# A change to a kernel

A Trainium2 kernel in raw Bass. Each change is traced through the code before it is run; then its result is given, and at the end why.

## The inputs

From the reference program:

~~~python
D_MODEL = 2048
BATCH = 1
SEQ = 256
DEPTH = 1
MIX_WIDTH = D_MODEL
MLA_WIDTH = D_MODEL // 2
HGRN_WIDTH = MIX_WIDTH - MLA_WIDTH
MLA_HEADS = 8
MLA_V_DIM = MLA_WIDTH // MLA_HEADS
MLA_NOPE_DIM = 128
MLA_ROPE_DIM = 64
MLA_Q_RANK = D_MODEL // 4
MLA_KV_RANK = D_MODEL // 8
ROPE_BASE = 10000.0
Q_BLOCK = 128
HGRN_HEADS = 8
HGRN_KEY_DIM = 128
HGRN_VAL_DIM = HGRN_WIDTH // HGRN_HEADS
HGRN_QK_WIDTH = HGRN_HEADS * HGRN_KEY_DIM
HGRN_CHUNK = 64
D_FF = 4 * D_MODEL
NORM_EPS = 1e-6
N_MOD = 6
IN_WIDTH = MLA_Q_RANK + MLA_KV_RANK + MLA_ROPE_DIM + 3 * HGRN_QK_WIDTH + 2 * HGRN_WIDTH
GRID_W = 64
WIN_R = 8
WIN_C = 16
ATTN_HEADS = 8
HEAD_DIM = 128
D_ATTN = ATTN_HEADS * HEAD_DIM
D_CONV = D_MODEL // 2
CONV_WIDTH = 31
CONV_PAD = CONV_WIDTH // 2
D_FF_2 = -(-8 * D_MODEL // (3 * 256)) * 256
EPS = 1e-6
IN_SPLITS = [D_ATTN, D_ATTN, D_ATTN, D_CONV, D_CONV, D_MODEL, D_MODEL]
N_IN = sum(IN_SPLITS)
_drawn_inputs = setup_inputs
def setup_inputs(seed=0):
    out = dict(first_inputs(seed))
    for name, value in second_inputs(seed + 1).items():
        if name != "x":
            out[name + "_2"] = value
    return out
def setup_inputs(seed=0):
    import zlib
    import numpy as np
    out = dict(_drawn_inputs(seed))
    spreads = {}
    factors = {'post_mix_g': 2.77,
     'pre_mlp_g': 2.831,
     'post_mlp_g': 2.819,
     'q_norm_g': 8.0,
     'kv_norm_g': 5.683,
     'hgrn_norm_g': 12.739,
     'hgrn_lb_logits_fwd': 3.093,
     'hgrn_lb_logits_bwd': 3.414,
     'rpb_2': 2.677,
     'conv_ln_b_2': 3.74,
     'b_dw_2': 2.782}
    for name, (base, spread) in spreads.items():
        noise = np.random.default_rng([zlib.crc32(name.encode()), seed]).standard_normal(out[name].shape)
        drawn = base * np.exp(spread * noise) if base else spread * noise
        out[name] = __import__('jax').numpy.asarray(drawn.astype(out[name].dtype))
    for name, factor in factors.items():
        out[name] = (out[name] * factor).astype(out[name].dtype)
    return out
~~~

## The kernel

This version passes the check below. Parts that the changes do not touch are left out, as marked.

~~~python
from contextlib import ExitStack
import numpy as np
import concourse.bass as bass
from concourse import mybir
F32 = mybir.dt.float32
F32R = mybir.dt.float32r
I32 = mybir.dt.int32
U8 = mybir.dt.uint8
ALU = mybir.AluOpType
ACT = mybir.ActivationFunctionType
AX = mybir.AxisListType
P = 128
T = 256
D = 2048
DT = D // P
HEADS = 8
KT = 4
CW = 256
NK = 2
NW = 512
SLOTS = 4
# ... lines 22 to 25 left out
EPS = 1e-6
Q_RANK, KV_RANK, ROPE = 512, 256, 64
D_FF, D_FF2 = 8192, 5632
N_MOD = 6
# ... lines 30 to 34 left out
PAD = TAPS // 2
LEVELS = [1, 2, 4, 8, 16, 32, 64]
N_STEPS = 2 * len(LEVELS)
ROUND_TAPS = 10, 4, 17
# ... lines 39 to 50 left out
C_IDENT, C_FLIP, C_RT, C_WIN, C_FREQ, C_HEAD = 0, 128, 256, 320, 384, 385
# ... lines 52 to 56 left out
    half = ROPE // 2
# ... lines 58 to 71 left out
        later, earlier = blocks[:, 1].ravel()[None], blocks[:, 0].ravel()[None]
# ... lines 73 to 81 left out
    def __init__(self, w, act, row_tile=0, row_tiles=DT, col0=0, width=CW, tiles=(0, P), out=None,
                 kind="plain", step=CW, tmp=None):
        self.w, self.act, self.row_tile, self.row_tiles = w, act, row_tile, row_tiles
        self.col0, self.width, self.tiles, self.out, self.kind = col0, width, tiles, out, kind
        self.step, self.tmp = step, tmp
        self.by_token = kind.startswith("tokens")
        depth = NK if self.by_token else KT
        self.chunks = [(k, min(depth, row_tiles - k)) for k in range(0, row_tiles, depth)]
class Phase:
    def __init__(self, name, iters, body, side=(), outer=False):
        self.name, self.iters, self.body, self.side = name, iters, body, list(side)
        self.chunks = [(b, k0, kn) for b, (lin, _, _) in enumerate(body) for k0, kn in lin.chunks]
        if outer:
            self.chunks.sort(key=lambda c: c[1])
        self.n_chunks = len(self.chunks)
        self.n_panels = len(body)
        self.slot_uses = [sum(j % SLOTS == s for j in range(self.n_chunks)) for s in range(SLOTS)]
# ... lines 99 to 101 left out
    pieces = 0
    for ph in phases:
        ph.piece0 = pieces
# ... lines 105 to 107 left out
    chunks, uses, panels, extras, halves = 0, list(uses), 0, 0, 0
    last = [None] * SLOTS
    for ph in phases:
        ph.chunk0, ph.use0, ph.panel0, ph.extra0, ph.half0 = chunks, list(uses), panels, extras, halves
        ph.last_before = list(last)
        for s in range(SLOTS):
            uses[s] += ph.slot_uses[s] * ph.iters
        ph.n_extra = sum(EXTRA[lin.kind] for lin, _, _ in ph.body)
# ... lines 116 to 123 left out
def build(nc, d, out):
    ctx = ExitStack()
    with ctx:
# ... lines 127 to 144 left out
        x_tok = place("x_tok", [P, 2, D], F32)
        acts_at = at[0]
        acts = place("acts", [P, DT, 2, T], F32R)
# ... lines 148 to 154 left out
        mods = place("mods", [P, N_MOD * DT], F32)
        gains = place("gains", [P, DT], F32)
        lb = place("lb", [P, 4, HEADS], F32)
        ring = place("ring", [P, 4, T], F32)
# ... lines 159 to 162 left out
        square = ring[:, 0:2, :].rearrange("p k t -> p (k t)")
        gate_col = place("gate_col", [P, DT], F32)
        lat_root = place("lat_root", [P, 2, 2], F32)
        y_sums = place("y_sums", [P, 2, D // NW], F32)
        x_sums = place("x_sums", [P, 2, D // NW], F32)
        y_root = place("y_root", [P, 2], F32)
        x_root = place("x_root", [P, 2], F32)
        big = at[0]
        size_tile = T * 4
        ps = ctx.enter_context(nc.psum_tensor("ps", [P, 8, 512], F32))
        ident = consts[:, C_IDENT:C_IDENT + P]
        v_rows = place("v_rows", [P, V_TILES, P], F32, big + 2 * D * 4)
        masks_i = place("masks_i", [P, 2 * len(LEVELS) * P // 2], I32, big + (2 * D + V_TILES * P) * 4)
        xh_0 = place("xh_0", [P, 2, D], F32, big + 24 * size_tile)
        x_turned = place("x_turned", [P, DT, T], F32, big + 48 * size_tile)
# ... lines 178 to 205 left out
        y_1 = place("y_1", [P, 2, D], F32, acts_at)
        xh_1 = place("xh_1", [P, 2, D], F32, big)
        row_1 = place("row_1", [P, D], F32, big + 16 * size_tile)
        ff_half = D_FF // 2 // P
        ff1 = place("ff1", [P, ff_half, 2, T], F32R, big)
        y_2 = place("y_2", [P, 2, D], F32, big + 2 * ff_half * size_tile)
        row_2 = place("row_2", [P, D], F32, big + (2 * ff_half + DT + 4) * size_tile)
# ... lines 213 to 229 left out
        y_4 = place("y_4", [P, 2, D], F32, acts_at)
# ... lines 231 to 247 left out
        w_or = lin(d["w_out"][0], acts[:, HEADS:], row_tile=HEADS, row_tiles=HEADS, width=NW, step=NW,
                   kind="tokens_add")
# ... lines 250 to 254 left out
        att_o = lin(d["w_attn_o_2"][0], heads_2, row_tiles=8, out=gate2[:, 0:16, :], kind="gated", tmp=tmp2)
        conv_o = lin(d["w_conv_o_2"][0], acts[:, 8:16], row_tiles=8, out=gate2[:, 0:16, :],
                     kind="gated_add", tmp=tmp2)
        out_2 = lin(d["w_out_2"][0], acts, width=NW, step=NW, kind="tokens")
# ... lines 259 to 262 left out
        phases = plan([
            Phase("in_s", 1, [(in_q, 0, 0), (in_kv, 0, 0), (l_v, 0, 0)], outer=True),
            Phase("in_v", 1, [(l_v, 1, 0)], sides(gate_a[0:6], range(1, 7))),
            Phase("uq", 1, [(uq, i, 0) for i in range(HEADS)], sides(gate_a[6:12], range(1, 7))),
            Phase("ukv", 1, [(ukv, i, 0) for i in range(HEADS)], sides(gate_a[12:15], (1, 3, 5))),
            Phase("in_f", 1, [(x, i, 0) for x in (l_f, l_b, l_q) for i in range(4)],
# ... lines 269 to 287 left out
        by_name = {ph.name: ph for ph in phases}
        landed = [sem(f"landed{s}") for s in range(SLOTS)]
        hi_ready = sem("hi_ready")
        lo_ready = sem("lo_ready")
        chunk_used = sem("chunk_used")
        half_ready = sem("half_ready")
        summed = sem("summed")
# ... lines 295 to 301 left out
        def chunk_seq(ph, it, j):
            return ph.chunk0 + it * ph.n_chunks + j
# ... lines 304 to 310 left out
        def panel_seq(ph, it, b):
            return ph.panel0 + it * ph.n_panels + b
# ... lines 313 to 327 left out
        def bank_pair(ph, b):
            return (ph.panel0 + b) % 2
        def summed_all(name):
            ph = by_name[name]
            return ph.panel0 + ph.n_panels * ph.iters
# ... lines 333 to 340 left out
            def __init__(self, sem_, base=0):
                self.sem, self.base = sem_, base
# ... lines 343 to 347 left out
        def count(name, steps):
            if name not in shared:
                shared[name] = [sem(name), 0]
            c = Count(*shared[name])
            shared[name][1] += steps
            return c
        class Split:
            def __init__(self, src, tiles, dst):
                self.src, self.tiles, self.dst = src, tiles, dst
                self.hi = count("split_hi", tiles // 2)
                self.lo = count("split_lo", tiles // 2)
        class Attention:
            def __init__(self, v, v_tok, prob, prob_t, dst, scale, bias=None, lag=1):
                self.dst = dst
                self.lag = lag
                self.v, self.v_tok, self.prob, self.prob_t = v, v_tok, prob, prob_t
                self.scale, self.bias = scale, bias
                self.v_turned = count("att_v_turned", UNITS)
                self.v_moved = count("att_v_moved", 4)
                self.scores = count("att_scores", UNITS)
                self.biased = count("att_biased", UNITS if bias is not None else 0)
                self.maxed = count("att_maxed", 2 * UNITS)
                self.exped = count("att_exped", UNITS)
                self.inverted = count("att_inverted", UNITS)
                self.normed = count("att_normed", UNITS)
                self.turned = count("att_turned", UNITS)
                self.moved = count("att_moved", UNITS)
                self.out = count("att_out", HEADS)
# ... lines 376 to 404 stand in the diff
        s_merged = Split(gate2, DT, acts)
# ... lines 406 to 411 stand in the diff
        const_set, cols_turned, cols_moved, x_parked = map(
            sem, ("const_set", "cols_turned", "cols_moved", "x_parked"))
        x_loads = sem("x_loads")
# ... lines 415 to 437 left out
        def _(sp):
# ... lines 439 to 487 left out
            for ph in phases[1:]:
                for j in range(ph.n_chunks):
# ... lines 490 to 492 left out
                    if ph.name == "w_or" and j == 6:
                        sp.wait_ge(ho_mm, HEADS)
                        load_x()
                if ph.iters > 1:
                    with sp.Fori(1, ph.iters) as it:
                        for j in range(ph.n_chunks):
                            chunk(ph, it, j, False)
# ... lines 500 to 506 stand in the diff
            sp.wait_ge(out_stored, 8 * 16)
        @block.gpsimd
        def _(pool):
            pool.dma_start(masks_i[:, :], d["masks"]).then_inc(late_loads, 16)
            for dst, src in vector_loads(d, v_rows, early=False):
                pool.dma_start(dst, src).then_inc(late_loads, 16)
            pool.dma_start(pos_i[ROPE:P, :],
                           d["positions"][0:1, :].to_broadcast([ROPE, T])).then_inc(pos_landed, 16)
            pool.wait_ge(summed, summed_all("down_1"))
            pool.wait_ge(*t_3.turned(DT))
            for r in range(GRID_ROWS):
                for i in range(GRID_ROWS):
                    src = bass.AP(d["rpb_2"].tensor,
# ... lines 520 to 524 left out
        def _(pe):
            def panel(ph, it, b, first):
# ... lines 527 to 531 left out
                for j in ids:
# ... lines 533 to 537 left out
                    for k in range(kn):
                        kk = k0 + k
                        at_first, at_last = j == ids[0] and k == 0, j == ids[-1] and k == kn - 1
                        for n, c in enumerate(lin_.tiles):
                            hi = w_hi[:, slot, k, c:c + P]
                            lo = w_lo[:, slot, k, c:c + P]
                            bank = 2 * pair + n
                            pe.matmul(ps[:, bank, :], hi, lin_.act[:, kk, :, :], start=at_first,
                                      stop=False, skip_group_check=True)
                            mm = pe.matmul(ps[:, bank, 0:T], lo, lin_.act[:, kk, 0, :], start=False,
# ... lines 548 to 568 stand in the diff
                if ph.name == "in_v":
                    pe.wait_ge(mods_done, BLOCKS)
                else:
# ... lines 572 to 590 stand in the diff
                    mm = pe.matmul(ps[:, 4 + k // 4, (k % 4) * P:(k % 4 + 1) * P],
                                   o.gain[:, k:k + 1].to_broadcast([P, P]), ident, start=True, stop=True)
                mm.then_inc(o.row_mm.sem, 1)
            def relu_tiles(name):
                return lambda k: (extra, by_name[name].extra0 + 3 * (k // 2))
            ready = {
                "uq": lambda k: (lat_lo, 6), "up_0": t_2.lo, "in_c": t_3.lo, "gate_up": t_4.lo,
                "w_oa": att1.lo, "w_or": lambda k: (h_lo, -(-k // 4)), "att_o": att2.lo,
                "conv_o": lambda k: s_conv.lo(k // 2), "out_2": lambda k: s_merged.lo(k // 2),
                "down_0": relu_tiles("up_0"), "down_1": relu_tiles("up_1"),
# ... lines 601 to 861 left out
            def before_up_0():
                pe.wait_ge(side_products, side_all("w_or"))
                pe.wait_ge(*o_1.row_moved(4))
                sum_mods(mod_acc, 2)
                pe.wait_ge(mods_done, 10)
                turn(t_2, range(8))
# ... lines 868 to 872 left out
            def before_in_c():
                turn(t_3, range(8))
# ... lines 875 to 890 left out
            def before_gate_up():
                turn(t_4, range(8))
# ... lines 893 to 913 left out
        def _(act):
            def round_chunk(ph, it, j, first):
                b, _, kn = ph.chunks[j]
                lin_, slot = ph.body[b][0], j % SLOTS
                uses = ph.use0[slot] + it * ph.slot_uses[slot] + j // SLOTS + 1
                act.wait_ge(landed[slot], uses * 16)
                free = freed(ph, it, j, first)
                if free is not None:
                    act.wait_ge(chunk_used, free)
                if lin_.by_token:
                    act.copy(wide[1][:, slot, 0:kn, 0:lin_.width],
                             wide[0][:, slot, 0:kn, 0:lin_.width]).then_inc(hi_ready, 1)
                else:
                    act.copy(w_hi[:, slot, 0:kn, 0:lin_.width],
                             w_raw[:, slot, 0:kn, 0:lin_.width]).then_inc(hi_ready, 1)
            def split(ph, it, b, first, ids):
                for j in ids:
                    round_chunk(ph, it, j, first)
                    if not (first and b == 0 and j < SLOTS):
                        beside(ph, it, j, first)
            def evict(ph, it, b, first):
                lin_ = ph.body[b][0]
                seq = panel_seq(ph, it, b)
                act.wait_ge(chunk_used, chunk_seq(ph, it, chunk_ids(ph, b)[-1]) + 1)
                if lin_.by_token:
                    token_squares(ph, b)
                    return
                pair, n = bank_pair(ph, b), len(lin_.tiles)
                if not (first and ph.panel0 + b < 2):
                    act.wait_ge(summed, seq - 1)
                act.copy(half_sum[:, pair, 0:n, :], ps[:, 2 * pair:2 * pair + n, T:2 * T]).then_inc(half_ready, 1)
                if lin_.kind == "gate":
                    act.wait_ge(summed, seq + 1)
                    if not first:
                        act.wait_ge(extra, extra_seq(ph, it, b))
                    act.activation(gate3[:, :, :], lin_.tmp[:, pair, :, :], ACT.Sigmoid).then_inc(sigmoid_ready, 1)
            def token_squares(ph, b):
# ... lines 951 to 953 left out
                if kind in ("tokens_raw", "tokens_part"):
                    cut = slice(p0 * lin_.step, p0 * lin_.step + lin_.width)
                    o = lin_.out[:, :, cut] if kind == "tokens_raw" else by_tokens[ph.name].y[:, :, cut]
                    if seq:
                        act.wait_ge(summed, seq)
                    act.copy(o, ps[:, bank:bank + 2, 0:lin_.width]).then_inc(summed, 1)
                    if ph.name == "in_s" and b < 2:
                        act.wait_ge(summed, seq + 1)
# ... lines 962 to 967 stand in the diff
                    if b or half:
                        act.wait_ge(*o.squared(2 * b + half))
                    if kind == "tokens":
                        if half == 1:
                            act.wait_ge(*o.weighed(b + 1))
                        src = ps[:, 2 * bank_pair(ph, b) + half, :]
                    else:
                        src = o.y[:, half, b * NW:(b + 1) * NW]
                    act.activation(square, src, ACT.Square,
                                   accum_out=y_sums[:, half, b:b + 1]).then_inc(o.squared.sem, 1)
# ... lines 978 to 984 left out
            def latent_norm():
# ... lines 986 to 988 left out
                for b, (tok, rank) in enumerate(((q_tok, Q_RANK), (kv_tok, KV_RANK))):
                    for half in range(2):
                        act.activation(tok[:, half, 0:rank], tok[:, half, 0:rank], ACT.Identity,
                                       scale=lat_root[:, b, half:half + 1]).then_inc(lat_scaled, 1)
            def latent_high():
                act.wait_ge(lat_turned, 1)
                for k in LATENT_ORDER:
                    src = ps[:, k % 4, k // 4 * T:(k // 4 + 1) * T]
                    if k == 6:
                        act.copy(kr[ROPE:P, :], src[ROPE:P]).then_inc(kr_moved, 1)
                    else:
                        act.activation(lat[:, k, 0, :], src, ACT.Identity, scale=latent_gain(k)).then_inc(lat_hi, 1)
            def keep_row(o):
                for i in range(4):
                    act.wait_ge(*o.row_mm(1))
                    act.copy(o.row[:, i * NW:(i + 1) * NW], ps[:, 4 + i, :]).then_inc(o.row_moved.sem, 1)
            def pieces():
# ... lines 1006 to 1035 stand in the diff
                    act.copy(s.dst[:, k:k + 2, 0, :], s.src[:, k:k + 2, :]).then_inc(s.hi.sem, 1)
            def move_values(tok, turned, moved):
                flat = tok.rearrange("p s h d -> p (s h d)")
                for i in range(4):
                    act.wait_ge(*turned(4 * i + 4))
                    act.copy(flat[:, i * 512:(i + 1) * 512], ps[:, 4 + i, :]).then_inc(moved.sem, 1)
            def attention_step(a, u):
                if u < UNITS:
                    act.wait_ge(*a.maxed(2 * u + 2))
                    if u >= 2:
                        act.wait_ge(*a.turned(u - 1))
                    src = ps[:, 4 + u % 2, 0:T] if a.bias is None else a.prob[:, u % 2, :]
                    act.activation(a.prob[:, u % 2, :], src, ACT.Exp, bias=small[:, u, 1:2],
                                   scale=a.scale if a.bias is None else 1.0,
                                   accum_out=small[:, u, 2:3]).then_inc(a.exped.sem, 1)
# ... lines 1051 to 1146 left out
            def hgrn_step(g):
# ... lines 1148 to 1159 left out
                if g == 24:
                    flat = qb[:].rearrange("p h t -> p (h t)")
                    squared = kf[:].rearrange("p h t -> p (h t)")
                    for i in range(4):
                        cut = slice(i * 512, (i + 1) * 512)
                        act.wait_ge(ho_mm, 2 * i + 2)
                        act.copy(flat[:, cut], ps[:, 4 + i, :]).then_inc(ho_moved, 1)
                        act.wait_ge(ho_moved, i + 1)
                        act.activation(squared[:, cut], flat[:, cut], ACT.Square).then_inc(ho_sq, 1)
                if g == 26:
                    root(rstd_h, ho_stat)
                if g == 29:
                    for i in range(2):
                        heads = slice(4 * i, 4 * i + 4)
                        act.wait_ge(h_out, 2 * i + 2)
# ... lines 1175 to 1193 stand in the diff
            def before_in_g():
                move_values(att2.v_tok[:], att2.v_turned, att2.v_moved)
            def before_conv_o():
                act.wait_ge(ln_norm, HEADS + 1)
                split_tiles(s_conv)
            def before_out_2():
                act.wait_ge(extra, extra_all("conv_o"))
# ... lines 1201 to 1216 stand in the diff
            def link(ins):
                ins.then_inc(dve_chain, 1)
                count[0] += 1
                dve.wait_ge(dve_chain, count[0])
            def remainder(ph, it, j):
                b, _, kn = ph.chunks[j]
                lin_, slot = ph.body[b][0], j % SLOTS
                dve.wait_ge(hi_ready, chunk_seq(ph, it, j) + 1)
                cut = (slice(None), slot, slice(0, kn), slice(0, lin_.width))
                raw, high, low = wide if lin_.by_token else (w_raw, w_hi, w_lo)
                dve.tensor_tensor(low[cut], raw[cut], high[cut].bitcast(F32), ALU.subtract).then_inc(lo_ready, 1)
            def split(ph, it, b, first, ids):
                for j in ids:
                    remainder(ph, it, j)
                    if not (first and b == 0 and j < SLOTS):
                        beside(ph, it, j, first)
# ... lines 1233 to 1294 left out
            def evict(ph, it, b, first):
# ... lines 1296 to 1326 left out
                else:
# ... lines 1328 to 1333 left out
                    hi = lin_.out[:, tiles, 0, :]
                    dve.tensor_scalar(hi, tmp, 1.0, None, ALU.mult).then_inc(extra, 1)
                    dve.wait_ge(extra, ex + 2)
                    dve.tensor_tensor(lin_.out[:, tiles, 1, :], tmp, hi.bitcast(F32), ALU.subtract).then_inc(extra, 1)
            def token_evict(ph, b):
                kind = ph.body[b][0].kind
# ... lines 1340 to 1345 stand in the diff
                    dve.tensor_tensor(o.y[:, :, cut], o.y[:, :, cut], ps[:, bank:bank + 2, :],
                                      ALU.add).then_inc(summed, 1)
                    if b:
                        weigh(o, b - 1)
                else:
                    if b == 0:
                        dve.wait_ge(*o.row_moved(4))
                    dve.tensor_tensor(o.y[:, 1, cut], ps[:, bank + 1, :], o.row[:, cut],
                                      ALU.mult).then_inc(o.weighed.sem, 1)
                    dve.wait_ge(*o.squared(2 * b + 1))
                    dve.tensor_tensor(o.y[:, 0, cut], ps[:, bank, :], o.row[:, cut],
                                      ALU.mult).then_inc(summed, 1)
            def weigh(o, b):
                cut = slice(b * NW, (b + 1) * NW)
                if b == 0:
                    dve.wait_ge(*o.row_moved(4))
                dve.wait_ge(*o.squared(2 * b + 2))
                dve.tensor_tensor(o.y[:, :, cut], o.y[:, :, cut],
                                  o.row[:, cut].rearrange("p (o n) -> p o n", o=1).to_broadcast([P, 2, NW]),
                                  ALU.mult).then_inc(o.weighed.sem, 1)
            def inverse_root(sums, ap, stat, squared):
                dve.wait_ge(*squared(8))
# ... lines 1368 to 1388 stand in the diff
                        n = k - 2
                        dve.wait_ge(*t.hi(n + 1))
                        hi = acts[:, n, 0, :].bitcast(F32)
# ... lines 1392 to 1406 stand in the diff
                dve.wait_ge(*stat(3))
            def latent_norm():
                dve.wait_ge(lat_squared, 4)
                for b, rank in enumerate((Q_RANK, KV_RANK)):
                    dve.tensor_scalar(lat_root[:, b, :], lat_root[:, b, :], 1.0 / rank, EPS, ALU.mult,
                                      ALU.add).then_inc(lat_stat, 1)
                dve.wait_ge(lat_stat, 3)
                dve.reciprocal(lat_root[:, :, :], lat_root[:, :, :]).then_inc(lat_stat, 1)
# ... lines 1415 to 1421 left out
            def scale_gain(name, scale):
                link(dve.scalar_tensor_tensor(gains[:, :], mods[:, scale * DT:(scale + 1) * DT], 1.0,
                                              column(name, 0, DT), ALU.add, ALU.mult))
# ... lines 1425 to 1498 left out
            def take_mods(groups, before, bank=4):
                dve.wait_ge(mod_mm, before + groups)
                at_ = 8 * before
                dve.tensor_tensor(mods[:, at_:at_ + 8 * groups], ps[:, bank, 0:8 * groups],
                                  column("b_mod", at_, 8 * groups), ALU.add).then_inc(mods_done, groups)
                dve.wait_ge(mods_done, before + groups)
# ... lines 1505 to 1671 left out
            def rope(i):
# ... lines 1673 to 1678 left out
                turned = ps[r, 4 + i % 4, 0:n * T].rearrange("p (h t) -> p h t", t=T)
                sin, cos = (cos_sin[r, k:k + 1, :].to_broadcast([ROPE, n, T]) for k in (1, 0))
                dve.tensor_tensor(rot[r, 0:n, :], turned, sin, ALU.mult).then_inc(rot_done, 1)
                dve.tensor_tensor(x, x, cos, ALU.mult).then_inc(rot_done, 1)
# ... lines 1683 to 1704 stand in the diff
                dve.wait_ge(z_done, 1)
            def before_att_o():
                dve.wait_ge(summed, summed_all("in_g"))
                dve.wait_ge(conv_step, TAPS * HEADS)
                dve.wait_ge(gates_sig, 1)
            def before_conv_o():
                split_tiles(s_conv)
                dve.wait_ge(gates_sig, 2)
# ... lines 1713 to 1737 stand in the diff
            elif opening:
                opening()
            if first and b == 0 and ph.name in hooks:
                hooks[ph.name]()
            if first and b == 0:
                for j in ids[:SLOTS]:
                    beside(ph, it, j, first)
            split(ph, it, b, first, ids[SLOTS:])
    before = None
    for ph in phases:
        last = len(ph.body) - 1
        run(ph, 0, True, before)
        if ph.iters > 1:
# ... lines 1751 to 1757 stand in the diff
    for name, rows in VECTORS:
        src = d[name].rearrange("a (r p) -> (a r) p", p=P) if name != "w_dw_2" else \
            d[name][0].rearrange("j (r p) -> (j r) p", p=P)
        done = 0
        while done < rows:
            tile, at_row = divmod(COLUMN[name] + done, P)
# ... lines 1764 to 1781 left out
    for key, a in arrays.items():
# ... lines 1783 to 1787 left out
~~~

## The check

Each version is built for the chip and then run in the instruction-level simulator with its race detector on. The run must end, and the outputs must be finite and agree with the reference within bounds. A version can fail by a data race, a semaphore race, a deadlock, NaN or inf, wrong values, a read of memory that it has not written, or a refusal by the build. The simulator fills memory that was never written with NaN and refuses most reads of bytes that still belong to an earlier tile. The race detector takes semaphore waits and drains, with what follows from them, as order. Queue order serves between TensorE's matmuls and transposes, except in the row-tile case below; on another engine it does not order a compute instruction's write after an earlier compute instruction's read, whatever the distance. It also counts as data races, when nothing orders them, two engines on one PSUM bank and 32-partition quadrant, reads included; two matmuls from different row tiles of one tiling mode into one bank and quadrant; and two Pool instructions in which different Q7 cores both read or both write the same 16 partitions, the cores being counted from each operand's start partition. A wait on an engine's compute instruction covers its earlier compute instructions. Most reads of SBUF or PSUM bytes last written under another tensor's name are refused, padding included.

## Change 1, to the kernel above

~~~diff
--- before.py
+++ after.py
@@ -376,29 +376,31 @@
                 self.hi = count("att_hi", HEADS)
                 self.lo = count("att_lo", HEADS)
         class Tokens:
-            def __init__(self, y, row, gain):
-                self.y, self.row, self.gain = y, row, gain
+            def __init__(self, y, row, gain, partial=False):
+                self.y, self.row, self.gain, self.partial = y, row, gain, partial
                 self.row_mm = count("row_mm", 1)
                 self.row_moved = count("row_moved", 4)
+                self.first_half = count("first_half", 1)
+                self.half_added = count("y_half_added", 1 if partial else 0)
                 self.squared = count("y_squared", 8)
-                self.weighed = count("y_weighed", 4)
-                self.stat = count("y_stat", 3)
+                self.weighed = count("y_weighed", 5 if partial else 4)
+                self.stat = count("y_stat", 6)
                 self.added = count("x_added", 8)
         class Turn:
-            def __init__(self, xh, gain, shift=None, parked=None):
+            def __init__(self, xh, gain, shift=None, parked=None, halves=2):
                 self.xh, self.gain, self.shift, self.parked = xh, gain, shift, parked
                 self.squared = count("x_squared", 8)
-                self.stat = count("x_stat", 3)
+                self.stat = count("x_stat", 3 * halves)
                 self.scaled = count("xh_scaled", 8)
                 self.turned = count("xh_turned", DT)
                 self.ring = count("h_ring", DT if shift else 0)
                 self.hi = count("h_high", DT)
                 self.lo = count("h_low", DT)
-        t_1 = Turn(xh_0, gains, (mods, 0), x_turned)
+        t_1 = Turn(xh_0, gains, (mods, 0), x_turned, 1)
         att1 = Attention(kv1[:, :, 1, :], v1_tok, prob1, prob1_t, att_out, MLA_SCALE, lag=2)
-        o_1 = Tokens(y_1, row_1, gate_col)
+        o_1 = Tokens(y_1, row_1, gate_col, True)
         t_2 = Turn(xh_1, gains, (mods, 3 * DT))
-        o_2 = Tokens(y_2, row_2, gate_col)
+        o_2 = Tokens(y_2, row_2, gate_col, True)
         t_3 = Turn(y_2, column("mix_pre_g_2", 0, DT))
         att2 = Attention(v2, v2_tok, prob2, prob2_t, heads_2, NA_SCALE, bias, lag=2)
         s_conv = Split(zc, HEADS, acts[:, HEADS:2 * HEADS])
@@ -406,6 +408,8 @@
         o_3 = Tokens(y_3, row_3, column("mix_post_g_2", 0, DT))
         t_4 = Turn(y_3, column("ffn_pre_g_2", 0, DT))
         o_4 = Tokens(y_4, row_4, column("ffn_post_g_2", 0, DT))
+        last_of = {"w_or": o_1, "down_1": o_2, "out_2": o_3, "down_2": o_4}
+        scale_order = (0, 0), (1, 0), (0, 1), (1, 1), (0, 2), (1, 2), (0, 3), (1, 3)
         by_tokens = {"w_oa": o_1, "w_or": o_1, "down_0": o_2, "down_1": o_2, "out_2": o_3, "down_2": o_4}
         dve_chain = sem("dve_chain")
         loads = sem("loads")
@@ -500,7 +504,7 @@
                             for piece in pieces_at(ph, j):
                                 side(ph, it, *piece)
             for g in range(8):
-                quarter, half = divmod(g, 2)
+                half, quarter = divmod(g, 4)
                 cut = slice(quarter * NW, (quarter + 1) * NW)
                 sp.wait_ge(*o_4.added(g + 1))
                 sp.dma_start(out[0, half * P:(half + 1) * P, cut], y_4[:, half, cut]).then_inc(out_stored, 16)
@@ -548,21 +552,25 @@
                                            stop=at_last, skip_group_check=True)
                     mm.then_inc(chunk_used, 1)
                     beside(ph, j, first)
-            def token_chunk(ph, j):
+            def token_chunk(ph, j, halves=(0, 1)):
                 b, k0, kn = ph.chunks[j]
                 lin_, bank, slot = ph.body[b][0], token_bank(ph, b), j % SLOTS
                 ids = chunk_ids(ph, b)
-                pe.wait_ge(lo_ready, chunk_seq(ph, 0, j) + 1)
+                if halves[0] == 0:
+                    pe.wait_ge(lo_ready, chunk_seq(ph, 0, j) + 1)
                 for k in range(kn):
                     at_first, at_last = j == ids[0] and k == 0, j == ids[-1] and k == kn - 1
                     hi, lo = (wide[i][:, slot, k, 0:lin_.width] for i in (1, 2))
-                    for half in range(2):
+                    for half in halves:
                         o = ps[:, bank + half, 0:lin_.width]
                         a_hi, a_lo = (lin_.act[:, k0 + k, i, half * P:(half + 1) * P] for i in range(2))
                         pe.matmul(o, a_hi, hi, start=at_first, stop=False, skip_group_check=True)
                         pe.matmul(o, a_hi, lo, start=False, stop=False, skip_group_check=True)
                         mm = pe.matmul(o, a_lo, hi, start=False, stop=at_last, skip_group_check=True)
-                mm.then_inc(chunk_used, 1)
+                if halves[-1] == 1:
+                    mm.then_inc(chunk_used, 1)
+                elif j == ids[-1]:
+                    mm.then_inc(last_of[ph.name].first_half.sem, 1)
             def token_panel(ph, b):
                 lin_ = ph.body[b][0]
                 seq = panel_seq(ph, 0, b)
@@ -572,19 +580,24 @@
                     pe.wait_ge(summed, seq - 1)
                 if b >= 2 and lin_.kind == "tokens":
                     pe.wait_ge(*by_tokens[ph.name].squared(2 * (b - 1)))
-                for j in chunk_ids(ph, b):
+                ids = chunk_ids(ph, b)
+                by_half = ids[-SLOTS:] if ph.name in last_of and b == ph.n_panels - 1 else []
+                for j in ids[:len(ids) - len(by_half)]:
                     if b == 0 and ph.name in ready:
                         pe.wait_ge(*ready[ph.name](sum(ph.chunks[j][1:])))
                     token_chunk(ph, j)
                     beside(ph, j, True)
+                for half in range(2):
+                    for j in by_half:
+                        token_chunk(ph, j, (half,))
             def turn(t, tiles):
                 for k in tiles:
-                    if k >= 4:
-                        pe.wait_ge(*(t.ring if t.shift else t.lo)(k - 3))
-                    pe.wait_ge(*t.scaled(2 * (k // 4) + 2))
+                    if k >= 8:
+                        pe.wait_ge(*(t.ring if t.shift else t.lo)(k - 7))
+                    pe.wait_ge(*t.scaled((3, 4, 6, 8)[k // 4]))
                     for half in range(2):
-                        mm = pe.transpose(ps[:, 4 + k % 4, half * P:(half + 1) * P],
-                                          t.xh[:, half, k * P:(k + 1) * P], ident)
+                        c = k // 4 % 2 * T + half * P
+                        mm = pe.transpose(ps[:, 4 + k % 4, c:c + P], t.xh[:, half, k * P:(k + 1) * P], ident)
                     mm.then_inc(t.turned.sem, 1)
             def spread_row(o):
                 for k in range(DT):
@@ -962,6 +975,8 @@
                         latent_squares(b)
                     return
                 o = by_tokens[ph.name]
+                if ph.name in last_of and b == ph.n_panels - 1:
+                    return
                 if kind == "tokens_add":
                     act.wait_ge(summed, panel_seq(ph, 0, b) + 1)
                 for half in range(2):
@@ -1006,30 +1021,58 @@
                 for i in range(8):
                     quarter, half = divmod(i, 2)
                     yield i, half, slice(quarter * NW, (quarter + 1) * NW)
-            def turn_norm(t, o=None):
+            def turn_norm(t):
                 for i, half, cut in pieces():
-                    if o:
-                        act.wait_ge(*o.added(i + 1))
                     if i:
                         act.wait_ge(*t.squared(i))
                     act.activation(square, x_tok[:, half, cut], ACT.Square,
                                    accum_out=x_sums[:, half, i // 2:i // 2 + 1]).then_inc(t.squared.sem, 1)
                 root(x_root[:, :], t.stat)
                 act.wait_ge(*t.stat(3))
-                for i, half, cut in pieces() if o else sorted(pieces(), key=lambda p: p[1]):
+                for i, half, cut in sorted(pieces(), key=lambda p: p[1]):
                     act.activation(t.xh[:, half, cut], x_tok[:, half, cut], ACT.Identity,
                                    scale=x_root[:, half:half + 1]).then_inc(t.scaled.sem, 1)
-            def turn_high(t):
-                for k in range(DT):
+            def square_last(o, ph, half):
+                b = ph.n_panels - 1
+                act.wait_ge(*o.squared(2 * b + half))
+                if o.partial:
+                    if half:
+                        act.wait_ge(summed, panel_seq(ph, 0, b) + 1)
+                    else:
+                        act.wait_ge(*o.half_added(1))
+                    src = o.y[:, half, b * NW:(b + 1) * NW]
+                else:
+                    if half:
+                        act.wait_ge(chunk_used, chunk_seq(ph, 0, ph.n_chunks - 1) + 1)
+                    else:
+                        act.wait_ge(*o.first_half(1))
+                    src = ps[:, 2 * bank_pair(ph, b) + half, :]
+                act.activation(square, src, ACT.Square,
+                               accum_out=y_sums[:, half, b:b + 1]).then_inc(o.squared.sem, 1)
+            def square_stream(o, t, half):
+                for quarter in range(4):
+                    n = 4 * half + quarter
+                    act.wait_ge(*o.added(n + 1))
+                    if quarter:
+                        act.wait_ge(*t.squared(n))
+                    act.activation(square, x_tok[:, half, quarter * NW:(quarter + 1) * NW], ACT.Square,
+                                   accum_out=x_sums[:, half, quarter:quarter + 1]).then_inc(t.squared.sem, 1)
+            def scale_half(t, half, quarter):
+                act.wait_ge(*t.stat(3 * half + 3))
+                cut = slice(quarter * NW, (quarter + 1) * NW)
+                act.activation(t.xh[:, half, cut], x_tok[:, half, cut], ACT.Identity,
+                               scale=x_root[:, half:half + 1]).then_inc(t.scaled.sem, 1)
+            def turn_high(t, tiles):
+                for k in tiles:
                     if t.shift is not None:
                         act.wait_ge(*t.ring(k + 1))
                         act.copy(acts[:, k, 0, :], ring[:, k % 4, :]).then_inc(t.hi.sem, 1)
                     else:
                         act.wait_ge(*t.turned(k + 1))
-                        act.activation(acts[:, k, 0, :], ps[:, 4 + k % 4, 0:T], ACT.Identity,
+                        act.activation(acts[:, k, 0, :], ps[:, 4 + k % 4, k // 4 % 2 * T:(k // 4 % 2 + 1) * T], ACT.Identity,
                                        scale=t.gain[:, k:k + 1]).then_inc(t.hi.sem, 1)
-            def root(ap, stat):
-                act.wait_ge(*stat(1))
+            def root(ap, stat, half=0):
+                act.wait_ge(*stat(3 * half + 1))
                 act.activation(ap, ap, ACT.Sqrt).then_inc(stat.sem, 1)
             def split_tiles(s):
                 for k in range(0, s.tiles, 2):
@@ -1175,19 +1218,37 @@
                         act.copy(acts[:, HEADS + 4 * i:HEADS + 4 * i + 4, 0, :], qb[:, heads, :]).then_inc(h_hi, 1)
             def load_root():
                 act.activation(spare[:, 1:2], spare[:, 0:1], ACT.Sqrt)
-            def boundary(o, t):
-                root(y_root[:, :], o.stat)
-                turn_norm(t, o)
-                turn_high(t)
-            def before_up_0():
-                boundary(o_1, t_2)
+            def boundary(o, t, before, ph):
+                square_last(o, before, 0)
+                root(y_root[:, 0:1], o.stat, 0)
+                square_stream(o, t, 0)
+                act.wait_ge(*t.squared(4))
+                square_last(o, before, 1)
+                root(x_root[:, 0:1], t.stat, 0)
+                root(y_root[:, 1:2], o.stat, 1)
+                scale_half(t, 0, 0)
+                round_chunk(ph, 0, 0, True)
+                square_stream(o, t, 1)
+                root(x_root[:, 1:2], t.stat, 1)
+                scale_half(t, 1, 0)
+                scale_half(t, 0, 1)
+                scale_half(t, 1, 1)
+                for quarter in range(4):
+                    if quarter:
+                        round_chunk(ph, 0, quarter, True)
+                    turn_high(t, range(4 * quarter, 4 * quarter + 4))
+                    if quarter < 2:
+                        scale_half(t, 0, quarter + 2)
+                        scale_half(t, 1, quarter + 2)
+            def finish(o, ph):
+                for half in range(2):
+                    square_last(o, ph, half)
+                    root(y_root[:, half:half + 1], o.stat, half)
             def before_down_0():
                 keep_row(o_2)
             def gate_z():
                 act.wait_ge(summed, summed_all("in_c"))
                 act.activation(cb, cb, ACT.Sigmoid).then_inc(cb_sig, 1)
-            def before_in_c():
-                boundary(o_2, t_3)
             def before_att_o():
                 act.wait_ge(summed, summed_all("in_g"))
                 act.activation(gate2[:, 0:DT, :], gate2[:, 0:DT, :], ACT.Sigmoid).then_inc(gates_sig, 1)
@@ -1201,16 +1262,14 @@
                 split_tiles(s_merged)
                 keep_row(o_3)
                 load_root()
-            def before_gate_up():
-                boundary(o_3, t_4)
-            hooks = {"in_v": latent_norm,
-                     "up_0": before_up_0, "down_0": before_down_0, "in_c": before_in_c,
+            boundaries = {"up_0": (o_1, t_2), "in_c": (o_2, t_3), "gate_up": (o_3, t_4)}
+            hooks = {"in_v": latent_norm, "down_0": before_down_0,
                      "in_qk": gate_z, "in_g": before_in_g, "att_o": before_att_o,
-                     "conv_o": before_conv_o, "out_2": before_out_2, "gate_up": before_gate_up,
-                     "down_2": load_root}
+                     "conv_o": before_conv_o, "out_2": before_out_2, "down_2": load_root}
             start()
-            follow_stream(act, phases[1:], split, evict, hooks, beside, after_opening)
-            root(y_root[:, :], o_4.stat)
+            follow_stream(act, phases[1:], split, evict, hooks, beside, after_opening,
+                          lambda ph, before: boundary(*boundaries[ph.name], before, ph), boundaries)
+            finish(o_4, by_name["down_2"])
         @block.vector
         def _(dve):
             count = [0]
@@ -1340,6 +1399,8 @@
                 if kind in ("tokens_raw", "tokens_part"):
                     return
                 o = by_tokens[ph.name]
+                if ph.name in last_of and b == ph.n_panels - 1:
+                    return
                 cut, bank = slice(b * NW, (b + 1) * NW), 2 * bank_pair(ph, b)
                 dve.wait_ge(chunk_used, chunk_seq(ph, 0, chunk_ids(ph, b)[-1]) + 1)
                 if kind == "tokens_add":
@@ -1368,21 +1429,51 @@
                 link(dve.tensor_reduce(ap, sums[:, :, :], AX.X, ALU.add))
                 dve.tensor_scalar(ap, ap, 1.0 / D, EPS, ALU.mult, ALU.add).then_inc(stat.sem, 1)
                 invert_root(ap, stat)
-            def residual(o, to):
-                for i in range(8):
-                    quarter, half = divmod(i, 2)
+            def half_root(sums, ap, stat, half):
+                link(dve.tensor_reduce(ap[:, half:half + 1], sums[:, half, :], AX.X, ALU.add))
+                dve.tensor_scalar(ap[:, half:half + 1], ap[:, half:half + 1], 1.0 / D, EPS, ALU.mult,
+                                  ALU.add).then_inc(stat.sem, 1)
+            def half_inverse(ap, stat, half):
+                dve.wait_ge(*stat(3 * half + 2))
+                dve.reciprocal(ap[:, half:half + 1], ap[:, half:half + 1]).then_inc(stat.sem, 1)
+                dve.wait_ge(*stat(3 * half + 3))
+            def add_last(o, ph, half):
+                b = ph.n_panels - 1
+                if o.partial:
+                    if half:
+                        dve.wait_ge(chunk_used, chunk_seq(ph, 0, ph.n_chunks - 1) + 1)
+                    else:
+                        dve.wait_ge(*o.first_half(1))
+                    y = o.y[:, half, b * NW:(b + 1) * NW]
+                    ins = dve.tensor_tensor(y, y, ps[:, 2 * bank_pair(ph, b) + half, :], ALU.add)
+                    ins.then_inc(*((summed, 1) if half else (o.half_added.sem, 1)))
+            def weigh_last(o, ph, half):
+                b = ph.n_panels - 1
+                y, row = o.y[:, half, b * NW:(b + 1) * NW], o.row[:, b * NW:(b + 1) * NW]
+                if o.partial:
+                    dve.tensor_tensor(y, y, row, ALU.mult).then_inc(o.weighed.sem, 1)
+                else:
+                    ins = dve.tensor_tensor(y, ps[:, 2 * bank_pair(ph, b) + half, :], row, ALU.mult)
+                    ins.then_inc(*((summed, 1) if half else (o.weighed.sem, 1)))
+            def residual(o, ph, to, half):
+                if o.partial or not half:
+                    dve.wait_ge(*o.weighed(4 + half))
+                else:
+                    dve.wait_ge(summed, summed_all(ph.name))
+                for quarter in range(4):
                     cut = slice(quarter * NW, (quarter + 1) * NW)
                     dve.scalar_tensor_tensor(to[:, half, cut], o.y[:, half, cut], y_root[:, half:half + 1],
                                              x_tok[:, half, cut], ALU.mult, ALU.add).then_inc(o.added.sem, 1)
-            def turn_low(t):
+            def turn_low(t, ph):
                 for k in range(DT + 2):
+                    if k in (4, 8, 12):
+                        remainder(ph, 0, k // 4)
                     if t.shift is not None and k < DT:
                         tile, c0 = t.shift
                         if k >= 4:
                             dve.wait_ge(*t.lo(k - 3))
-                        if t.parked is None:
-                            dve.wait_ge(*t.turned(k + 1))
-                        src = ps[:, 4 + k % 4, 0:T] if t.parked is None else t.parked[:, k, :]
+                        dve.wait_ge(*t.turned(k + 1))
+                        src = ps[:, 4 + k % 4, k // 4 % 2 * T:(k // 4 % 2 + 1) * T]
                         dve.tensor_scalar(ring[:, k % 4, :], src, t.gain[:, k:k + 1],
                                           tile[:, c0 + k:c0 + k + 1], ALU.mult, ALU.add).then_inc(t.ring.sem, 1)
                     if k >= 2:
@@ -1392,15 +1483,47 @@
                         if t.shift is not None:
                             ins = dve.tensor_tensor(acts[:, n, 1, :], ring[:, n % 4, :], hi, ALU.subtract)
                         else:
-                            ins = dve.scalar_tensor_tensor(acts[:, n, 1, :], ps[:, 4 + n % 4, 0:T],
+                            src = ps[:, 4 + n % 4, n // 4 % 2 * T:(n // 4 % 2 + 1) * T]
+                            ins = dve.scalar_tensor_tensor(acts[:, n, 1, :], src,
                                                            t.gain[:, n:n + 1], hi, ALU.mult, ALU.subtract)
                         ins.then_inc(t.lo.sem, 1)
                 dve.wait_ge(*t.lo(DT))
-            def boundary(o, t, phase):
-                inverse_root(y_sums, y_root[:, :], o.stat, o.squared)
-                dve.wait_ge(summed, summed_all(phase))
-                residual(o, x_tok)
-                inverse_root(x_sums, x_root[:, :], t.stat, t.squared)
+            def boundary(o, t, before, ph):
+                if o.partial:
+                    weigh(o, 2)
+                add_last(o, before, 0)
+                dve.wait_ge(*o.squared(7))
+                half_root(y_sums, y_root, o.stat, 0)
+                weigh_last(o, before, 0)
+                half_inverse(y_root, o.stat, 0)
+                if ph.name == "up_0":
+                    dve.wait_ge(x_loads, 64)
+                residual(o, before, x_tok, 0)
+                add_last(o, before, 1)
+                dve.wait_ge(*t.squared(4))
+                half_root(x_sums, x_root, t.stat, 0)
+                dve.wait_ge(*o.squared(8))
+                half_root(y_sums, y_root, o.stat, 1)
+                half_inverse(x_root, t.stat, 0)
+                weigh_last(o, before, 1)
+                half_inverse(y_root, o.stat, 1)
+                residual(o, before, x_tok, 1)
+                remainder(ph, 0, 0)
+                if ph.name == "up_0":
+                    take_mods(2, 8)
+                    scale_gain("pre_mlp_g", 4)
+                dve.wait_ge(*t.squared(8))
+                half_root(x_sums, x_root, t.stat, 1)
+                half_inverse(x_root, t.stat, 1)
+                turn_low(t, ph)
+            def finish(o, ph):
+                for half in range(2):
+                    add_last(o, ph, half)
+                    dve.wait_ge(*o.squared(7 + half))
+                    half_root(y_sums, y_root, o.stat, half)
+                    weigh_last(o, ph, half)
+                    half_inverse(y_root, o.stat, half)
+                    residual(o, ph, o.y, half)
             def invert_root(ap, stat):
                 dve.wait_ge(*stat(2))
                 dve.reciprocal(ap, ap).then_inc(stat.sem, 1)
@@ -1683,22 +1806,9 @@
                 dve.wait_ge(rot_done, 3 * i + 2)
                 dve.tensor_tensor(x, x, rot[r, 0:n, :], ALU.add).then_inc(rot_done, 1)
                 dve.wait_ge(rot_done, 3 * i + 3)
-            def before_up_0():
-                weigh(o_1, 3)
-                dve.wait_ge(*o_1.weighed(4))
-                take_mods(2, 8)
-                scale_gain("pre_mlp_g", 4)
-                dve.wait_ge(x_loads, 64)
-                boundary(o_1, t_2, "w_or")
-                turn_low(t_2)
             def before_down_0():
                 take_mods(2, 10)
                 gate_gain("post_mlp_g", 5)
-            def before_in_c():
-                weigh(o_2, 3)
-                dve.wait_ge(*o_2.weighed(4))
-                boundary(o_2, t_3, "down_1")
-                turn_low(t_3)
             def gate_z():
                 dve.wait_ge(cb_sig, 1)
                 dve.tensor_tensor(z, ca, cb, ALU.mult).then_inc(z_done, 1)
@@ -1713,25 +1823,27 @@
             def before_out_2():
                 dve.wait_ge(extra, extra_all("conv_o"))
                 split_tiles(s_merged)
-            def before_gate_up():
-                boundary(o_3, t_4, "out_2")
-                turn_low(t_4)
+            boundaries = {"up_0": (o_1, t_2), "in_c": (o_2, t_3), "gate_up": (o_3, t_4)}
             hooks = {"in_v": latent_norm,
-                     "up_0": before_up_0,
-                     "down_0": before_down_0, "in_c": before_in_c, "in_qk": gate_z,
-                     "att_o": before_att_o, "conv_o": before_conv_o, "out_2": before_out_2,
-                     "gate_up": before_gate_up}
+                     "down_0": before_down_0, "in_qk": gate_z,
+                     "att_o": before_att_o, "conv_o": before_conv_o, "out_2": before_out_2}
             start()
-            follow_stream(dve, phases[1:], split, evict, hooks, beside)
-            inverse_root(y_sums, y_root[:, :], o_4.stat, o_4.squared)
-            dve.wait_ge(summed, summed_all("down_2"))
-            residual(o_4, y_4)
-def follow_stream(eng, phases, split, evict, hooks, beside, opening=None):
+            follow_stream(dve, phases[1:], split, evict, hooks, beside,
+                          boundary=lambda ph, before: boundary(*boundaries[ph.name], before, ph),
+                          boundaries=boundaries)
+            finish(o_4, by_name["down_2"])
+def follow_stream(eng, phases, split, evict, hooks, beside, opening=None, boundary=None, boundaries=()):
     def run(ph, it, first, before):
         for b in range(len(ph.body)):
             ids = chunk_ids(ph, b)
-            split(ph, it, b, first, ids[:SLOTS])
-            if b:
+            turned = first and b == 0 and ph.name in boundaries
+            if turned:
+                boundary(ph, before[0])
+            else:
+                split(ph, it, b, first, ids[:SLOTS])
+            if turned:
+                pass
+            elif b:
                 evict(ph, it, b - 1, first)
             elif before:
                 evict(*before)
@@ -1751,7 +1863,6 @@
             with eng.Fori(1, ph.iters) as it:
                 run(ph, it, False, (ph, it - 1, last, False))
         before = (ph, ph.iters - 1, last, ph.iters == 1)
-    evict(*before)
 def chunk_ids(ph, b):
     return [j for j, (bb, _, _) in enumerate(ph.chunks) if bb == b]
 def vector_loads(d, v_rows, early):
~~~

### Trace

1. Hunks in order.
 - `Tokens`/`Turn`: adds `partial`, `first_half`, `half_added`, `weighed` 4 or 5, `stat` 6 (or 3 per half).
 - `last_of` is added, and an unused `scale_order`.
 - SP final store: half-major order of g.
 - `token_chunk`/`token_panel`: the last panel's last four chunks run half 0, then half 1.
 - `turn`: PSUM banks 4-7 now hold two tiles each, in columns 0-255 and 256-511; waits become `k - 7` and `(3, 4, 6, 8)`.
 - ACT: `token_squares` skips the last panel; new `square_last`, `square_stream`, `scale_half`, and `turn_high` by range.
 - ACT `boundary`/`finish`: replace three hooks.
 - DVE: `token_evict` skips the last panel; new `half_root`, `add_last`, `weigh_last`, `residual` by half, `turn_low` with remainders, `boundary`, `finish`.
 - `follow_stream`: a boundary branch replaces the first split and evict; the final `evict` goes.

2. Half-panel matmuls. For `w_or`, 8 row tiles at depth 2 give 4 chunks a panel, so `by_half` is all of panel 3. Half 0 waits each `lo_ready`; half 1 does not, but PE has already passed those waits. `chunk_used` rises only in half 1, and `first_half` rises on chunk j == ids[-1] of half 0. The slots stay held until half 1. Could ACT need such a slot too early? Its first `round_chunk` of the next phase comes after `square_last(o, before, 1)`, which needs the final `chunk_used` directly or through `summed`. No cycle arises there.
 Accumulation groups: half 0 and half 1 lie in banks `bank` and `bank + 1`, each with its own start. This closes.

3. Counts on the token side.
 - Panels 0-2 give `squared` 6. `square_last` half 0 waits 2*3+0 = 6 and makes 7; half 1 waits 7 and makes 8.
 - With `partial`, eviction of panel 2 runs `weigh(o, 1)`, the boundary runs `weigh(2)`, then `weigh_last` makes 4 and 5, and `residual` waits 4 + half.
 - For `tokens`, panels 0-2 make `weighed` 3, half 0 makes 4, and half 1 increments `summed`, which `residual` waits through `summed_all`.
 - `stat`: DVE 1, ACT 2, DVE 3, then 4, 5, 6. Each step waits for the one before, through `3 * half + 1` and `3 * half + 2`. All agree.

4. Does the boundary deadlock? DVE: add 0, y root 0, residual 0 (`added` 1-4), add 1, wait `t.squared(4)`, x root 0, wait `o.squared(8)`, y root 1. ACT: square 0, y root 0, stream 0 (waits `added` 1-4), square 1, x root 0, y root 1, `scale_half(t, 0, 0)`, round chunk 0, stream 1. DVE then waits `hi_ready` in `remainder(ph, 0, 0)`, which ACT has issued without needing anything later from DVE. In `turn_low`, k=4 waits chunk 1's rounding; ACT issues that after `turn_high` 0-3, which needs only `ring(4)`, made at k=0..3, or `turned(4)`. No cycle appears in the printed lines.

5. Shared `square`, which aliases `ring`. ACT rewrites it at stream 1 quarter 0 with no direct wait on square 1. However `root(y_root[:, 1:2], o.stat, 1)` waited stat 4, which DVE raised after `o.squared(8)`. That orders the writes. DVE's `ring` writes come after `t.squared(8)`. This closes.

6. In-place and aliased tiles. For t_3, `xh` is `y_2`; `scale_half(t, 0, 0)` overwrites half 0, whose last reader `residual` half 0 precedes `added(4)`, which ACT waits for. `acts` over `y_1`: the first write in `turn_high` follows `added(8)`. These close.

7. `turn`, by hand for t_2. For k=0..3 PE waits `scaled(3)`, covering (0,0), (1,0) and (0,1) in ACT's order, and writes banks 4, 5, 6, 7, columns 0-255. For k=4 the condition `k >= 8` is false, so the only wait is `scaled(4)`. It then writes `ps[:, 4 + k % 4, c:c + P]` with c = 256 and 384: bank 4 again, all partitions. The bytes differ from tile 0's.
 Who else is on bank 4? DVE at k=0 does `dve.wait_ge(*t.turned(k + 1))`, that is turned(1), then reads `ps[:, 4, 0:256]` into `ring`. Its completion increments `t.ring` to 1.
 Is PE's k=4 ordered after that read? The old line waited `ring(1)` at k=4; the new one waits ring first at k=8. `scaled(4)` comes from ACT's `scale_half(t, 1, 1)`, which ACT issues before `turn_high`, hence before any wait on `ring`. So the path to `scaled(4)` carries nothing from DVE's read.
 Is the read ordered after PE's k=4 instead? Its wait is turned(1), which covers only the transpose of k=0. PE's k=4 follows k=0, so this gives no order either.
 The two accesses are unordered: different columns, same bank, same quadrants.

8. Does disjointness of columns excuse it? No. The Trainium skill's PSUM page says that a different address in the same bank and quadrant still collides, that different engines must be kept apart by bank and quadrant rather than by address, and that the hardware neither arbitrates nor stalls. The check counts this as a data race, reads included.

9. Do left-out lines supply an order? `turn(t_2, range(8))` is printed as one call, so the loop from k=3 to k=4 has only the printed waits. PE's earlier wait on `mods_done` precedes the whole call and so precedes tile 0. DVE's `take_mods` read of bank 4 is covered by that wait, but the `ring` reads come later.

10. The same fault repeats. For t_3 and t_4, ACT reads bank 4 for tile 0 after turned(1), again with nothing holding PE's k=4. There ACT's `turn_high` of tile 4 can also read bank 4 beside DVE's low read of tile 0: ACT waits only turned(5). For k=8 of t_3 and t_4, PE waits `lo(1)`, although tile 4 in the other half of bank 4 may still be being read.

11. Remaining places. `finish` replaces the removed final `evict`: panel 2 is evicted inside the last `run`, and `add_last`/`weigh_last` cover panel 3. DVE's `added` order is half 0 quarters 0-3, then half 1, matching SP's `divmod(g, 4)`. Operands are legal: DVE and ACT read PSUM, with at most one PSUM tensor input each.

12. Ranking. The printed waits show no cycle, and counts and values agree. The unordered PE write of tile 4 against the reader of tile 0 in bank 4 exists on every schedule of the first boundary, `up_0`. The forecast is a data race reported as a PSUM bank conflict on banks 4-7 there; the reservation is only that no run has shown it.

Verdict before the run: it fails with a data race (chance of passing: 8 in 100).

### Result

The version failed with a data race.

~~~text
PsumBankConflict: PSUM bank conflict (core 0): DVE READ(ps) and the earlier PE WRITE(ps) both use PSUM bank 4, partitions 0-31, and nothing orders them: the earlier instruction is PE instruction #2786 and engine DVE is only synchronized with PE instructions through #2778.
Prior Instruction I-5267 :  PE Matmult out=[dt.float32@ps_set+2432:[[4096, 128], [1, 128]]] in=[dt.float32@consts_56_set:[[401, 128], [1, 128]], dt.float32@xh_1_105_set+2560:[[4096, 128], [1, 128]]] start_tensor_calc=True stop_tensor_calc=True is_transpose=True tile_size=(128, 128) tile_position=(0, 0)  update:S[xh_turned]++1
Current Instruction I-16973 : DVE TensorScalarPtr wait:S[xh_turned]>=17 out=[dt.float32@ring_63_set:[[1024, 128], [1, 256]]] in=[dt.float32@ps_set+2048:[[4096, 128], [1, 256]], dt.float32@gains_61_set:[[16, 128], [1, 1]], dt.float32@mods_60_set+48:[[96, 128], [1, 1]]] op0=AluOpType.mult reverse0=False op1=AluOpType.add reverse1=False apply_transpose=False is_tensor_scalar_addr=False is_scalar_tensor_tensor=False is_tensor_tensor_scan=False negate_second_output=False  update:S[h_ring]++1
~~~

## Trying a fix

Step 7 found it: DVE's `xh_turned` >= 17 read is tile 0 of `t_2`; PE #2786, at `ps_set+2432`, is tile 4's second half in bank 4. PE needs the release of tile `k - 4`; the one wait in `turn` also mends step 10's cases.

~~~diff
--- before.py
+++ after.py
@@ -593,6 +593,6 @@
             def turn(t, tiles):
                 for k in tiles:
-                    if k >= 8:
-                        pe.wait_ge(*(t.ring if t.shift else t.lo)(k - 7))
+                    if k >= 4:
+                        pe.wait_ge(*(t.ring if t.shift else t.lo)(k - 3))
                     pe.wait_ge(*t.scaled((3, 4, 6, 8)[k // 4]))
                     for half in range(2):
~~~

PE enters a bank only after `ring` or `lo` shows the previous tile there read; `lo` also follows ACT's `hi` read. The new risk is a cycle through the remainders at k = 4, 8 and 12, but ACT rounds chunks 1, 2 and 3 after tiles already turned, so none shows. PE's calls for tiles 8 to 15 are left out, and later boundaries have not run yet, so a hidden second fault remains possible. Chance of passing: 85 in 100.

The patched version passed the check.

The run confirms that ordering PE behind the last read of tile `k - 4` clears the conflict, with no cycle at any boundary; the patched version was not run on a chip. The patch cures the fault at all three boundaries through the one `turn`. It gives up PE's lead of eight tiles, so the second 256 columns of each bank no longer let PE run further ahead. The rest of the change stays.

## Why change 1 failed

The rule that decides the case is in the Trainium skill's PSUM page and in the check: accesses of different engines to one bank and quadrant that nothing orders can collide whatever the address, reads included. Before the change each bank held one tile at a time, and the wait for `(k - 3)` from k = 4 protected even the first reuse of a bank.

Results on a chip can be harmed: an overlap raises `PSUM_COLLISION`, and colliding reads mostly return wrong data.

The trace in hindsight. The forecast was right. Step 7 decided it: it named bank 4, PE's tile 4 against DVE's tile 0, in the boundary of `up_0`, and the message shows that pair. Step 9 quoted the printed `turn(t_2, range(8))`, so the finding did not rest on left-out lines.

The result settles that no left-out wait orders the pair. The further conflicts of step 10 (ACT's read against PE's tile 4, ACT's tile 4 beside DVE's tile 0, and k = 8 against reads of tile 4) were not reached in the failing run. The patched version has none of them: its wait for `(k - 3)` from k = 4 closes each one. It keeps the boundary order of ACT and DVE in which step 4 found no cycle.

To carry over. When a change packs two tiles into one PSUM bank, check that every writer and reader of that bank on different engines is ordered for the whole bank and quadrant, including the first fill of the second half; disjoint columns give no protection.
